# A change to a kernel

A Trainium2 kernel in raw Bass. Each change is traced through the code before it is run; then its result is given, and at the end why.

## The inputs

From the reference program:

~~~python
D_MODEL = 1024
BATCH = 1
SEQ = 256
DEPTH = 1
M_HEADS = 4
M_HEAD_DIM = 128
M_WIDTH = M_HEADS * M_HEAD_DIM
M_CONV = 4
M_CHUNK = 64
A_HEADS = 8
A_HEAD_DIM = 64
A_WIDTH = A_HEADS * A_HEAD_DIM
MOBA_BLOCK = 256
MOBA_TOPK = 3
Q_BLOCK = 64
ROPE_THETA = 10000.0
D_FF = ((8 * D_MODEL + 3 * 256 - 1) // (3 * 256)) * 256
N_MOD = 6
IN_SPLITS = (M_WIDTH, M_WIDTH, M_WIDTH, M_WIDTH, M_HEADS, M_HEADS, A_WIDTH, A_WIDTH, A_WIDTH, D_MODEL, D_MODEL)
D_IN = 4 * M_WIDTH + 2 * M_HEADS + 3 * A_WIDTH + 2 * D_MODEL
F_GATE_OFFSET = 4 * M_WIDTH + M_HEADS
RMS_EPS = 1e-6
POOL_WINDOWS = (2, 4, 8, 16)
N_POOL_GROUPS = len(POOL_WINDOWS)
POOL_GROUP_DIM = D_MODEL // 8
POOL_WIDTH = N_POOL_GROUPS * POOL_GROUP_DIM
SSD_WIDTH = D_MODEL
SSD_HEAD_DIM = 64
SSD_HEADS = SSD_WIDTH // SSD_HEAD_DIM
SSD_GROUPS = 2
HEADS_PER_GROUP = SSD_HEADS // SSD_GROUPS
SSD_STATE = 128
SSD_CONV = 4
SSD_CHUNK = 128
CONV_DIM = SSD_WIDTH + 2 * SSD_GROUPS * SSD_STATE
PEER_HEADS = 8
D_KEY = 256
def setup_inputs(seed=0):
    out = dict(first_inputs(seed))
    for name, value in second_inputs(seed + 1).items():
        if name != "x":
            out[name + "_2"] = value
    return out
def setup_inputs(seed=0):
    import zlib
    import numpy as np
    out = dict(_drawn_inputs(seed))
    spreads = {}
    factors = {'ada_b': 2.704,
     'norm1_g': 8.0,
     'norm2_g': 7.099,
     'conv_b': 64.0,
     'm_norm_g': 8.0,
     'norm_mix_2': 6.003,
     'norm_ffn_2': 22.064,
     'pool_b_2': 8.0,
     'pool_scale_2': 3.61,
     'conv_b_2': 21.836,
     'd_skip_2': 200.0,
     'ssd_norm_2': 36.118,
     'norm_final_2': 25.711}
    for name, (base, spread) in spreads.items():
        noise = np.random.default_rng([zlib.crc32(name.encode()), seed]).standard_normal(out[name].shape)
        drawn = base * np.exp(spread * noise) if base else spread * noise
        out[name] = jnp.asarray(drawn.astype(out[name].dtype))
    for name, factor in factors.items():
        out[name] = (out[name] * factor).astype(out[name].dtype)
    return out
~~~

## The kernel

This version passes the check below. Parts that the changes do not touch are left out, as marked.

~~~python
from contextlib import ExitStack, contextmanager
import concourse.bass as bass
from concourse import mybir
F32 = mybir.dt.float32
F32R = mybir.dt.float32r
I32 = mybir.dt.int32
U32 = mybir.dt.uint32
ALU = mybir.AluOpType
ACT = mybir.ActivationFunctionType
AX = mybir.AxisListType
P = 128
T = 256
NT = T // P
D = 1024
KC = D // P
# ... lines 16 to 37 left out
TOK_BLOCKS = 4
# ... lines 39 to 93 left out
    before = {c: c.n for c in per}
# ... lines 95 to 103 left out
        self.eng, self.sem, self.count = eng, sem, Count()
# ... lines 105 to 132 left out
def two_mixers_program(nc, x, c, c_2, pos, cols_in, bias_tok, pool_w, keys, ada, ada2, gates, tok, feat, proj,
                       wout, gateup, down, dt, win2, wout2, query, expert_down, expert_up, out):
    with ExitStack() as ctx:
# ... lines 136 to 138 left out
        def sem(name):
            if name not in sems:
                sems[name] = ctx.enter_context(nc.semaphore(name))
            return sems[name]
        psA = ctx.enter_context(nc.psum_tensor("psA", [P, BANKS, 512], F32))
# ... lines 144 to 160 left out
        ones = sb("ones", [P, P])
# ... lines 162 to 165 left out
        scale_cols = sb("scale_cols", [P, 2, KC])
        eps = sb("eps", [P, 1])
        late = sb("late", [P, 2304])
        taken = [0]
        def part(tensor, at, *shape):
            n = 1
            for s in shape:
                n *= s
            v = tensor[:, at:at + n]
            names = "abcd"[:len(shape)]
            if len(shape) > 1:
                v = v.rearrange(f"p ({' '.join(names)}) -> p {' '.join(names)}",
                                **{k: s for k, s in zip(names[1:], shape[1:])})
            return v
        def temp(*shape):
            at = taken[0]
            n = 1
            for s in shape:
                n *= s
            taken[0] += n
            assert taken[0] <= 32768, taken[0]
            return part(arena, at, *shape)
        ADA_SLOTS = 4
        ada_ring = temp(ADA_SLOTS, D)
        c_row = temp(2, D)
        BIAS_AT = taken[0]
        bias_rows = temp(2048)
        bias_hi, bias_lo = [at_place(n, ARENA + BIAS_AT + at, 512, F32R)[:, :]
# ... lines 194 to 199 stand in the diff
        v_tok = temp(NT, 512)
        v_ext = temp(NT, MH, MD + 1)
        xn = temp(KC, T)
        qkT = temp(2, 4, T)
        convT = temp(2 * MH, T)
        probs = temp(AH, 3 * P)
        probsT = temp(AH, 3 * P)
        trig = temp(4, NT, 32)
        assert taken[0] <= 32768
        y_tok = part(arena, 2 * KC * T, NT, D)
        nd = part(arena, ADA_SLOTS * D + 2 * D, NT * MH, MD + 1)
        TOKS_AT = ADA_SLOTS * D + 2 * D + 2048 + Z_N * T
        def split_in(name, at, n):
            return [at_place(name + k, ARENA + at + i * n * T, n * T, F32R)[:, :].rearrange("p (k t) -> p k t", t=T)
                    for i, k in enumerate(("_hi", "_lo"))]
        yaT = part(arena, TOKS_AT, 4, T)
        ymT = part(arena, TOKS_AT + 1024, MH, T)
        PROBS_AT = TOKS_AT + 2048 + 1024 + NT * MH * (MD + 1) + 2048 + 2048 + 2048
        y_hi, y_lo = split_in("y", PROBS_AT - 2048, 8)
        mw = part(xn.rearrange("p a b -> p (a b)"), 0, MH, 3 * P)
        F_AT = ADA_SLOTS * D + 2 * D + 2048
        fT = part(arena, F_AT, FC, T)
        f_hi, f_lo = [at_place(n, ARENA + at, FC * T, F32R)[:, :].rearrange("p (k t) -> p k t", t=T)
                      for n, at in (("f_hi", F_AT + FC * T), ("f_lo", TOKS_AT + 2048 + 1024 + 1032 + 2048))]
        assert F_AT + 2 * FC * T <= TOKS_AT + 2048 + 1024 + 1032
        after = ADA_SLOTS * D + 2 * D
        keysT = part(arena, after, 16, NK)
        z2T = part(arena, after + 2048, 24, T)
# ... lines 228 to 232 left out
        xs_tok = part(arena, at, NT, D)
        at += NT * D
# ... lines 235 to 253 left out
        mix_hi, mix_lo = split_in("mix", ADA_SLOTS * D + 4096, MIXC)
# ... lines 255 to 289 left out
        pick_a = part(late, 256, NT * QH, TOPK)
        pick_b = part(late, 512, NT * QH, TOPK)
        idx = part(late, 768, NT * QH, 2, TOPK)
        picked = part(late, 1280, 3, NT * QH * TOPK)
        picksT = part(late, 0, 3, T)
        work = part(spare, 0, NT, 2, NK)
        work2 = part(spare, 512, NT, NK)
        i16 = part(spare, 768, NT, 3, TOPK).bitcast(U32)
        v16 = part(spare, 864, NT, 2, TOPK)
        cand = part(spare, 1024, NT, TOPK, TOPK)
        cand2 = part(spare, 1536, NT, TOPK * TOPK)
        pick_ab = part(rinv, 0, NT * QH, TOPK).bitcast(U32)
        pick_u = part(mask_st, 0, NT * QH, TOPK).bitcast(U32)
        GROUPS = 2
        hot = part(spare, 0, GROUPS, 2, GROUP, NK)
        pick_ps = psD[:, IOTA_BANK, 0:T].rearrange("p (a k) -> p a k", k=TOPK)
        iota_ps = psD[:, IOTA_BANK, T:T + NK]
        def col(name, j=0, n=1, parts=P):
            a, w = COLS[name]
            assert j + n <= w
            return cols[0:parts, a + j:a + j + n]
        def sel(h, heads):
            return ident[0:heads, h:h + 1].broadcast_to([heads, P])
        raw_full = [sem(f"raw_full{s}") for s in range(SLOTS)]
        ada_full = [sem(f"ada_full{s}") for s in range(ADA_SLOTS)]
        hi_ready, lo_ready, half_used, ada_used = sem("hi_ready"), sem("lo_ready"), sem("half_used"), sem("ada_used")
        a_ready, a_drained = sem("a_ready"), sem("a_drained")
        d_ready, d_drained = sem("d_ready"), sem("d_drained")
# ... lines 318 to 329 stand in the diff
                units.n += 1
                if n >= SLOTS:
                    v = 2 * (n - SLOTS) + 2
                    sp.wait_ge(lo_ready, v if units.loop is None else units.loop * 2 + v)
                dst = raw[:, n % SLOTS * 1024:(n % SLOTS + 1) * 1024]
                if width < 1024:
                    dst = dst.rearrange("p (a n) -> p a n", n=width)
                sp.dma_start(dst, src).then_inc(raw_full[n % SLOTS], 16)
            def load_ada(src):
                n = adas.n
                adas.n += 1
                if n >= ADA_SLOTS:
                    sp.wait_ge(ada_used, adas.value(ADA_SLOTS))
                sp.dma_start(ada_ring[:, n % ADA_SLOTS, :], src).then_inc(ada_full[n % ADA_SLOTS], 16)
            def stream(src, n, beside=None):
                turns, rest = divmod(n, 4)
                with repeat(sp, turns, {units: 4, adas: 4} if beside else {units: 4}) as i:
                    for j in range(4):
                        load(src(i * 4 + j))
                        if beside:
                            load_ada(beside(i * 4 + j))
                for j in range(turns * 4, n):
                    load(src(j))
            tok_chunks = tok.rearrange("(b q) p n -> p b q n", b=TOK_BLOCKS)
            for kc in range(KC):
                load_ada(ada[kc])
                load_ada(ada[KC + kc])
                load(tok_chunks[:, 0:2, kc // 2, kc % 2 * 512:kc % 2 * 512 + 512], 512)
# ... lines 358 to 365 left out
            for u in range(Z_N):
# ... lines 367 to 369 left out
                if u == 12:
                    sp.dma_start(c_row[:, 1, :], c_2.broadcast_to([P, D])).then_inc(sem("c_in"), 16)
# ... lines 372 to 396 left out
            sp.wait_ge(d_drained, D_AT["down"] + 4)
            sp.dma_start(pool_wt, pool_w[:, :, :]).then_inc(sem("pool_w_in"), 16)
            sp.dma_start(keysT, keys[:, :, :]).then_inc(sem("keys_in"), 16)
# ... lines 400 to 406 left out
            for k in range(KC // 2):
                sp.wait_ge(sem("y_ready"), 2 * k + 2)
                sp.dma_start(out[:, 2 * k:2 * k + 2, :], mT[:, 2 * k:2 * k + 2, :]).then_inc(sem("out_stored"), 16)
            sp.wait_ge(sem("out_stored"), 16 * (KC // 2))
        @block.gpsimd
        def _(pool):
# ... lines 413 to 422 left out
            nc.gpsimd.memset(ones[:, :], 1.0).then_inc(sem("consts"), 1)
            halves = Count()
            def lower_weights(n_units):
                for _ in range(2 * n_units):
                    n = halves.n
                    halves.n += 1
                    pool.wait_ge(hi_ready, halves.value())
                    s = n % SLOTS
                    nc.gpsimd.tensor_tensor(w_lo[:, s * HALF:(s + 1) * HALF], raw[:, n % 8 * HALF:(n % 8 + 1) * HALF],
                                            w_hi[:, s * HALF:(s + 1) * HALF].bitcast(F32),
                                            ALU.subtract).then_inc(lo_ready, 1)
            def sum_heads():
                for k in range(1, KC // 2):
                    pool.wait_ge(sem("y_squares"), k + 1)
                    own(nc.gpsimd.tensor_tensor(xn2[:, 0:2, :], xn2[:, 0:2, :], xn2[:, 2 * k:2 * k + 2, :], ALU.add))
                nc.gpsimd.tensor_tensor(xn2[:, 0, :], xn2[:, 0, :], xn2[:, 1, :], ALU.add).then_inc(sem("y_sums"), 1)
            for first, n in ((0, DVE_FIRST), (DVE_LAST, MIX_FIRST + 2 - DVE_LAST),
                             (MIX_FIRST + 2, UNITS - DVE_LOWERS - MIX_FIRST - 2)):
                halves.n = 2 * first
                if first == MIX_FIRST + 2:
                    sum_heads()
                elif first:
                    pool.wait_ge(lo_ready, halves.n)
                lower_weights(n % 4)
                with repeat(pool, n // 4, {halves: 8}):
                    lower_weights(4)
        @block.scalar
        def _(act):
            A = Empty(act, psA, a_ready, a_drained)
            own = Own(act, sem("act_own"))
# ... lines 453 to 458 stand in the diff
            halves = Count()
            def next_stage():
                next_stage.n += 1
            next_stage.n = 0
            def split_half():
                n = halves.n
                halves.n += 1
                if n >= SLOTS:
                    act.wait_ge(half_used, halves.value(SLOTS) + next_stage.n)
                if n % 2 == 0:
                    at = 16 * (n // 8 + 1)
                    act.wait_ge(raw_full[n // 2 % SLOTS], at if halves.loop is None else halves.loop * 2 + at)
                nc.scalar.copy(w_hi[:, n % SLOTS * HALF:(n % SLOTS + 1) * HALF],
                               raw[:, n % 8 * HALF:(n % 8 + 1) * HALF]).then_inc(hi_ready, 1)
            def split(n_units=1):
                for _ in range(2 * n_units):
                    split_half()
            def table_of_roots():
                nc.scalar.activation(one_root, eps[:, 0:1], ACT.Sqrt)
            def square(src, sq, j, n, ready, signal):
                act.wait_ge(*ready)
                nc.scalar.activation(sq[:, j:j + n, :], src[:, j:j + n, :], ACT.Square,
                                     scale=D ** -0.5).then_inc(sem(signal), 1)
            def squares(src, sq, ready, signal="sq_ready"):
                for k in range(KC // 2):
                    square(src, sq, 2 * k, 2, ready(k), signal)
            def roots_of(name):
                if name == "ssq_both":
                    A.count.n += 1
                    act.wait_ge(a_ready, A_AT[name] + 1)
                    b = psA[:, A_AT[name] % BANKS, :]
                    sums = b[:, 0:2 * NT].rearrange("p (t c) -> p c t", c=2)
                    nc.scalar.activation(roots[:, 0, :], sums[:, 0, :], ACT.Sqrt,
                                         bias=eps[:, 0:1]).then_inc(sem("x_roots"), 1)
                    nc.scalar.activation(roots[:, 1, :], sums[:, 1, :], ACT.Sqrt,
                                         bias=eps_both).then_inc(sem("roots"), 1)
                else:
                    A.free(nc.scalar.activation(rms[:, :], A.bank()[:, 0:T], ACT.Sqrt, bias=eps[:, 0:1]))
            def norm_modulated(name, sq, shifts, ready=None):
                if ready:
                    squares(xT[:, :, :], sq, ready)
                roots_of(name)
                for j in range(KC):
                    norm_modulated.n += 1
                    act.wait_ge(sem("xn_ready"), norm_modulated.n)
                    nc.scalar.activation(h_hi[:, j, :], sq[:, j, :], ACT.Identity, bias=shifts[:, j:j + 1],
                                         scale=1.0).then_inc(sem("h_hi"), 1)
            norm_modulated.n = 0
            act.wait_ge(sem("eps_set"), 1)
            for k in range(KC // 2):
# ... lines 509 to 521 stand in the diff
            act.wait_ge(sem("angles"), 1)
            nc.scalar.activation(trig[:, 0:2, :, :], trig[:, 0:2, :, :], ACT.Sin).then_inc(sem("trig"), 1)
            def first_h(j):
                act.wait_ge(ada_used, 2 * j + 2)
                nc.scalar.activation(scale_cols[:, 0, j:j + 1], mods[:, 0, KC + j:KC + j + 1], ACT.Identity,
                                     bias=scale_b[:, j:j + 1], scale=col("norm1", j))
                own(nc.scalar.activation(mods[:, 0, j:j + 1], mods[:, 0, j:j + 1], ACT.Identity,
                                         bias=col("ada_b", j), scale=1.0))
                act.wait_ge(sem("x_inverted"), j + 1)
                own(nc.scalar.activation(xn[:, j, :], xn[:, j, :], ACT.Identity, bias=mods[:, 0, j:j + 1],
                                         scale=scale_cols[:, 0, j:j + 1]))
                nc.scalar.copy(h_hi[:, j, :], xn[:, j, :]).then_inc(sem("h_hi"), 1)
            act.wait_ge(sem("scale_b"), 1)
            for j in range(0, KC, 2):
                split(1)
                first_h(j)
# ... lines 538 to 543 stand in the diff
                nc.scalar.activation(r_e[0:n, :], r_abs[0:n, :], ACT.Exp, scale=-1.0).then_inc(sem("row_exp"), 1)
                if between:
                    between()
                act.wait_ge(sem("row_u"), k + 1)
                nc.scalar.activation(r_l[0:n, :], r_u[0:n, :], ACT.Ln).then_inc(sem("row_ln"), 1)
            split(1)
            for t in range(NT):
                A.free(nc.scalar.copy(v_tok[:, t, :], A.bank()))
            split(5)
            for t in range(NT):
                A.free(nc.scalar.copy(v_ext[:, t, :, 0:MD], A.bank().rearrange("p (h d) -> p h d", h=MH)))
            A.count.n += 1
            def qk_bias(j):
                split(1)
                at = D_AT["qk"] + j
                act.wait_ge(d_ready, at + 1)
                b = psD[:, at % BANKS, :]
                nc.scalar.activation(b[:, T:2 * T], b[:, 0:T], ACT.Identity,
                                     bias=col("b_feat", j)).then_inc(sem("qk_biased"), 1)
            split(1)
            qk_bias(0)
            log1p_exp(0, lambda: qk_bias(1))
            for j in range(2, 7):
                qk_bias(j)
            act.wait_ge(sem("m_rows"), 1)
            nc.scalar.activation(r_e[0:MH, :], r_t[0:MH, :], ACT.Exp, scale=-1.0).then_inc(sem("exp_m"), 1)
            qk_bias(7)
            def m_silu(first):
                for j in range(first, first + 4):
                    act.wait_ge(d_drained, D_AT["qk"] + j + 1)
                    nc.scalar.activation(convT[:, j, :], convT[:, j, :], ACT.Silu,
# ... lines 575 to 596 left out
            def upper_ym():
                for j in range(MH):
                    act.wait_ge(d_drained, D_AT["ymT"] + j + 1)
                    nc.scalar.copy(y_hi[:, j, :], ymT[:, j, :]).then_inc(sem("y_hi"), 1)
# ... lines 601 to 607 left out
            for u in range(8, Z_N):
# ... lines 609 to 611 left out
                if u in BESIDE_Z:
                    step, first = BESIDE_Z[u]
                    for j in range(first, first + 2):
                        b = A.bank()
                        if step == "qkT":
                            A.free(nc.scalar.copy(qkT[:, j % 2, j // 2, :], b[:, 0:T]))
                        elif step == "probsT":
                            A.free(nc.scalar.copy(probsT[:, j, :], b[:, 0:3 * P]))
                        else:
                            nc.scalar.copy(y_hi[:, MH + j, :], b[:, 0:T])
                            A.free(nc.scalar.copy(yaT[:, j, :], b[:, 0:T]))
# ... lines 623 to 626 left out
            c_to_banks()
            next_stage()
            def upper_m(j):
                act.wait_ge(d_drained, D_AT["proj"] + 2 * j + 2)
                nc.scalar.copy(h_hi[:, j, :], mT[:, j, :]).then_inc(sem("m_hi"), 1)
# ... lines 632 to 637 left out
            table_of_roots()
# ... lines 639 to 644 left out
            def f_upper(j):
                act.wait_ge(d_drained, j + (D_AT["up"] + 1))
                nc.scalar.copy(f_hi[:, j, :], fT[:, j, :]).then_inc(sem("f_hi"), 1)
            def gate(j):
                split(2)
                A.free(nc.scalar.activation(fT[:, j, :], A.bank()[:, 0:T], ACT.Silu))
# ... lines 651 to 659 left out
            for at, n, src in ((0, T, mask_st[:, :]), (T, P, mask_st[:, 0:P])):
                nc.scalar.copy(mask_r[:, at:at + n], src).then_inc(sem("decay_consts"), 1)
            nc.scalar.copy(ident_r, ident[:, :]).then_inc(sem("decay_consts"), 1)
            for at in (0, P, 2 * P):
                nc.scalar.copy(u_rows[0:LOW_ROWS + SH, at:at + P],
# ... lines 665 to 669 left out
            table_of_roots()
# ... lines 671 to 677 left out
            def xbc_silu(j):
                act.wait_ge(d_drained, D_AT["xbc"] + j + 1)
                nc.scalar.activation(xbcT[:, j, :], xbcT[:, j, :], ACT.Silu,
# ... lines 681 to 685 left out
            for at, n in ((0, 0), (T, P)):
                nc.scalar.copy(u_rows[0:SH, at:at + T - n], r_u[0:SH, n:T]).then_inc(sem("u_upper"), 1)
# ... lines 688 to 691 left out
            for j in range(KC):
                if j < KC - 1:
                    split(1)
                A.free(nc.scalar.activation(z2T[:, Z2_Z + j, :], A.bank()[:, 0:T], ACT.Silu))
# ... lines 696 to 699 left out
            for h in range(SH):
                if h % 2 == 0 and h // 2 < NPOOL:
                    A.free(nc.scalar.copy(z2T[:, Z2_POOL + h // 2, :], A.bank()[:, 0:T]))
# ... lines 703 to 710 left out
            def upper_mix(j):
                nc.scalar.copy(mix_hi[:, j, :], mixT[:, j, :]).then_inc(sem("mix_hi"), 1)
# ... lines 713 to 716 left out
            table_of_roots()
# ... lines 718 to 733 left out
            for j in range(2 * QH):
# ... lines 735 to 738 left out
                A.free(nc.scalar.copy(xn2[:, j % 4, :], b[:, 0:T]))
# ... lines 740 to 744 left out
            with repeat(act, EARLY // 4, {A.count: 4, halves: 8}) as i:
                for j in range(4):
                    activate(U[:, i * 4 + j, :])
                    nc.scalar.copy(U[:, i * 4 + (j + P - LATE), :], ones[:, :].unsqueeze(1).broadcast_to([P, 2, P]))
# ... lines 749 to 757 left out
            for j in range(P - LATE + EARLY, P, 2):
                nc.scalar.copy(arena[:, j * T:(j + 2) * T],
                               ones[:, :].unsqueeze(1).broadcast_to([P, 4, P])).then_inc(sem("last_ones"), 1)
# ... lines 761 to 767 left out
            def u_upper(j, slot):
                nc.scalar.copy(u_hi[:, slot, :], U[:, j, :]).then_inc(sem("u_hi"), 1)
# ... lines 770 to 782 left out
            for h in range(2):
                act.wait_ge(sem("y_banks"), 2 * h + 1)
                nc.scalar.copy(y_tok[:, 0, h * HALF:(h + 1) * HALF], psA[:, 2 * h, :]).then_inc(sem("y_first"), 1)
# ... lines 786 to 788 left out
        def _(dve):
# ... lines 790 to 798 left out
            def ada_block(which, j, c=None):
                n = ada_n.n
                ada_n.n += 1
                s = n % ADA_SLOTS
                at = 16 * (n // ADA_SLOTS + 1)
                dve.wait_ge(ada_full[s], at if ada_n.loop is None else ada_n.loop * 4 + at)
                V.scalar_tensor_tensor(out=ada_ring[:, s, :], in0=ada_ring[:, s, :], scalar=1.0,
                                       in1=c_row[:, which, :] if c is None else c, op0=ALU.mult, op1=ALU.mult,
                                       accum_out=mods[:, which, bass.ds(j, 1)]).then_inc(ada_used, 1)
# ... lines 808 to 816 left out
            def ada_bias(which, lo, hi, bias, blocks):
                dve.wait_ge(ada_used, blocks)
# ... lines 819 to 841 left out
            def norm_modulated(name, xn_, gain, shift):
# ... lines 843 to 854 left out
                if name == "ssq_both":
                    dve.sem_inc(a_drained, 1)
# ... lines 857 to 867 left out
                own(V.tensor_scalar(trig[:, 3, :, :], trig[:, 3, :, :], MAGIC, -MAGIC, ALU.add, ALU.add))
                for n, piece in enumerate(TWO_PI):
                    own(V.scalar_tensor_tensor(out=r, in0=trig[:, 3, :, :], scalar=-piece, in1=ang if n == 0 else r,
                                               op0=ALU.mult, op1=ALU.add))
                if quarter:
                    own(V.tensor_scalar(r, r, 1.5707963267948966, None, ALU.add))
                last = V.tensor_scalar(r, r, PI_BELOW, -PI_BELOW, ALU.min, ALU.max)
                if k == 0:
                    own(last)
            last.then_inc(sem("angles"), 1)
            V.scalar_tensor_tensor(out=scale_b, in0=col("ada_b", KC, KC), scalar=1.0, in1=col("norm1", 0, KC),
                                   op0=ALU.add, op1=ALU.mult).then_inc(sem("scale_b"), 1)
            rows = slice(0, TOK_BLOCKS)
            V.tensor_copy(block_r[rows, :], ident[rows, 0:TOK_BLOCKS]).then_inc(sem("bias_lo"), 1)
            dve.wait_ge(sem("bias_hi"), 1)
            V.tensor_tensor(bias_lo[rows, :], bias_rows[rows, 0:512], bias_hi[rows, :].bitcast(F32),
                            ALU.subtract).then_inc(sem("bias_lo"), 1)
            for k in range(2):
                dve.wait_ge(sem("x_squares"), 2 * k + 2)
                own(V.tensor_tensor(xn[:, 4 * k:4 * k + 2, :], xn[:, 4 * k:4 * k + 2, :],
                                    xn[:, 4 * k + 2:4 * k + 4, :], ALU.add))
            own(V.tensor_tensor(xn[:, 0:2, :], xn[:, 0:2, :], xn[:, 4:6, :], ALU.add))
            V.tensor_tensor(xn[:, 0, :], xn[:, 0, :], xn[:, 1, :], ALU.add).then_inc(sem("x_sums"), 1)
            def inverted(j):
                V.tensor_tensor(xn[:, j, :], xT[:, j, :], rinv[:, :], ALU.mult).then_inc(sem("x_inverted"), 1)
            def first_h_lo(j):
                dve.wait_ge(sem("h_hi"), j + 1)
                lower(h_lo[:, j, :], xn[:, j, :], h_hi[:, j, :], "h_lo")
# ... lines 896 to 908 stand in the diff
            norm_modulated.n = KC
            dve.wait_ge(sem("trig"), 1)
            Dr.count.n += 1
            for b in range(2):
                for t in range(NT):
                    bank = Dr.bank()
                    turned = bank.rearrange("p (g d) -> p g d", d=32)
                    dst = toks[:, t, b * 512:(b + 1) * 512]
                    cos, sin = [trig[:, z, t, :].unsqueeze(1).broadcast_to([P, 16, 32]) for z in range(2)]
                    V.tensor_tensor(dst.rearrange("p (g d) -> p g d", d=32), turned, cos, ALU.mult)
                    own(V.tensor_tensor(turned, turned, sin, ALU.mult))
                    d, s = [v.rearrange("p (h z d) -> p z h d", z=2, d=32) for v in (dst, bank)]
# ... lines 921 to 926 stand in the diff
            b = psA[:, A_AT["gates"] % BANKS, :]
            own(V.tensor_scalar(r_i[0:MH, :], b[0:MH, 0:T], col("b_i", parts=MH), None, ALU.add))
            own(V.tensor_scalar(r_f[0:MH, :], b[32:32 + MH, 0:T], col("b_f", parts=MH), None, ALU.add))
            dve.sem_inc(a_drained, 1)
            def log1p_exp(k, n, beside=None):
                V.scalar_tensor_tensor(out=r_abs[0:n, :], in0=r_f[0:n, :], scalar=-1.0, in1=r_f[0:n, :],
                                       op0=ALU.mult, op1=ALU.max).then_inc(sem("row_abs"), 1)
                dve.wait_ge(sem("row_exp"), k + 1)
                V.tensor_scalar(r_u[0:n, :], r_e[0:n, :], 1.0, None, ALU.add).then_inc(sem("row_u"), 1)
                if beside:
                    beside()
                dve.wait_ge(sem("row_u"), k + 1)
                own(V.tensor_scalar(r_t[0:n, :], r_u[0:n, :], -1.0, None, ALU.add))
                own(V.tensor_tensor(r_t[0:n, :], r_e[0:n, :], r_t[0:n, :], ALU.subtract))
                own(V.reciprocal(r_abs[0:n, :], r_u[0:n, :]))
                own(V.tensor_tensor(r_t[0:n, :], r_t[0:n, :], r_abs[0:n, :], ALU.mult))
                dve.wait_ge(sem("row_ln"), k + 1)
                own(V.tensor_tensor(r_l[0:n, :], r_l[0:n, :], r_t[0:n, :], ALU.add))
            def conv_pair(j, dst, weights, at, biased=None):
                w = COLS[weights][0]
                banks = []
                for k in range(2):
                    b = Dr.bank()
                    if biased is not None:
                        dve.wait_ge(biased, j + k + 1)
                    banks.append(b[:, at:at + T])
                for back in range(CONV):
                    for k in range(2):
# ... lines 955 to 984 left out
            dve.sem_inc(sem("m_cols"), 1)
            for h in range(AH):
# ... lines 987 to 991 left out
                if h % 2 == 1:
                    ada_block(0, h // 2 + 19)
# ... lines 994 to 996 left out
            for h in range(MH):
# ... lines 998 to 1000 left out
                dve.sem_inc(sem("m_args"), 1)
                if h % 2 == 1:
                    ada_block(0, h // 2 + 23)
# ... lines 1004 to 1014 left out
            for j in range(2):
                ada_block(0, 25 + j)
            for h in range(MH):
# ... lines 1018 to 1025 left out
                if h == 1:
                    for j in range(2):
                        ada_block(0, 27 + j)
# ... lines 1029 to 1037 left out
            ada_block(0, 29)
            dve.wait_ge(sem("m_rms"), 1)
            own(V.reciprocal(m_stat[:, 4, :], m_stat[:, 3, :]))
            V.tensor_tensor(nd[:, :, 0:MD], nd[:, :, 0:MD],
                            m_stat[:, 4, :].unsqueeze(2).broadcast_to([P, NT * MH, MD]),
# ... lines 1043 to 1048 left out
            ada_block(0, 30)
# ... lines 1050 to 1061 left out
            dve.wait_ge(sem("c_banks"), 4)
            for j in range(KC):
# ... lines 1064 to 1069 left out
                if 1 <= j < 4:
                    ada_block(0, j + 30, c_banks)
# ... lines 1072 to 1086 left out
            for j in range(KC):
# ... lines 1088 to 1091 left out
                if j < 6:
                    ada_block(0, j + 34, c_banks)
# ... lines 1094 to 1115 left out
            for j in range(FC):
                lower_weights()
                if 2 <= j:
                    ada_block(1, j - 2)
                lower_weights()
                up_chunk(j, j > 0)
                if j >= 2 and j % 2 == 1:
                    ada_block(1, j // 2 + 19)
# ... lines 1124 to 1126 left out
            for j in range(20):
                if j < 18:
                    ada_block(*((0, j + 40) if j < 8 else (1, j + 22)))
# ... lines 1130 to 1166 left out
            for j in range(4):
                t, side = divmod(j, 2)
                heads = slice(side * SH // 2, (side + 1) * SH // 2)
                Dr.free(V.tensor_tensor(
                    xs_tok[:, t, side * 512:(side + 1) * 512].rearrange("p (h d) -> p h d", d=SP),
                    Dr.bank().rearrange("p (h d) -> p h d", d=SP),
                    s_cols[:, 1, t, heads].unsqueeze(2).broadcast_to([P, SH // 2, SP]), ALU.mult))
            for g in range(SG):
                Dr.free(V.tensor_copy(cbT[:, g, :], Dr.bank()[:, 0:3 * P]), settle=True)
            def ssd_weights(j):
# ... lines 1177 to 1179 left out
                V.tensor_tensor(w, w, cbT[:, g, :].unsqueeze(1).broadcast_to([P, 2, 3 * P]),
# ... lines 1181 to 1231 left out
            dve.sem_inc(a_drained, 2)
            residual_all(mods[:, 1, 2 * KC:3 * KC])
            norm_modulated("ssq_ffn", xn2, scale_cols[:, 1, :], mods[:, 1, 3 * KC:4 * KC])
            for j in range(2 * QH):
                Dr.free(V.tensor_copy(scores[:, :, j, :], Dr.bank()[:, 0:NT * NK].rearrange("p (t n) -> p t n", t=NT)),
                        settle=j == 2 * QH - 1)
                if j % 2 == 0:
                    ada_block(1, j // 2 + 40)
            ada_bias(1, 5, 6, "ada_b2", 96)
            own(V.tensor_tensor_scan(iota_k, ones[:, :], mask_ts[:, 0:P], -1.0, ALU.add, ALU.max))
            def step(fn):
                for t in range(NT):
                    dve.wait_ge(own.sem, own.count.value(1))
                    dve.sem_inc(sem("top_steps"), 1)
# ... lines 1246 to 1254 left out
            with repeat(dve, QH, {own.count: NT * 20}) as h:
# ... lines 1256 to 1260 left out
                step(lambda t: V.tensor_tensor(cand[:, t, :, :],
                                               v16[:, t, 0, :].unsqueeze(2).broadcast_to([P, TOPK, TOPK]),
                                               v16[:, t, 1, :].unsqueeze(1).broadcast_to([P, TOPK, TOPK]), ALU.add))
# ... lines 1264 to 1269 left out
            for z in range(2):
# ... lines 1271 to 1273 left out
                for i in range(TOPK):
                    last = V.scalar_tensor_tensor(out=eq[:, i, :, :], in0=pick_ps, scalar=float(i),
                                                  in1=idx[:, :, z, i:i + 1].broadcast_to([P, NT * QH, TOPK]),
# ... lines 1277 to 1280 left out
            V.tensor_tensor(gates, top_v, top_v[:, :, 0:1].broadcast_to([P, NT * QH, TOPK]),
# ... lines 1282 to 1285 left out
            V.tensor_tensor(gates, gates, rsums.unsqueeze(2).broadcast_to([P, NT * QH, TOPK]),
# ... lines 1287 to 1291 left out
            def one_hots(t):
# ... lines 1293 to 1297 left out
                V.tensor_tensor(first, iota_ps.unsqueeze(1).broadcast_to([P, GROUP, NK]),
                                picksT[:, 0, bass.ds(t, GROUP)].unsqueeze(2).broadcast_to([P, GROUP, NK]),
# ... lines 1300 to 1360 left out
        def _(pe):
            A = Fill(pe, psA, a_ready, a_drained)
            Dr = Fill(pe, psD, d_ready, d_drained)
            mm = nc.tensor.matmul
# ... lines 1365 to 1377 left out
            def product(o, w, m, start, stop, opens=False):
                first = mm(o, w[0], m[0], start=start, stop=False, skip_group_check=True)
                if opens:
                    begun(first)
                mm(o, w[0], m[1], start=False, stop=False, skip_group_check=True)
                return mm(o, w[1], m[0], start=False, stop=stop, skip_group_check=True)
            def inverse_rows(o, diag, signal, n):
                for t in range(NT):
                    pe.wait_ge(sem(signal), n + t + 1)
                    last = mm(o[:, t * P:(t + 1) * P], ones[:, :], diag[:, t, :], start=True, stop=True)
                return last
            def ssq(src):
                b = A.bank()
                for j in range(KC):
# ... lines 1392 to 1394 left out
                    last = mm(b[:, 0:T], ones[:, :], src[:, j, :], start=j == 0, stop=j == KC - 1)
                A.full(last)
            def ssq_both(src, weights, between):
                b = A.bank()
                for j in range(KC):
# ... lines 1400 to 1402 left out
                    for t in range(NT):
                        last = mm(b[:, 2 * t:2 * t + 2], src[:, j, t * P:(t + 1) * P], weights[:, j, :],
# ... lines 1405 to 1424 left out
            def keep_clock(bank, n):
                for _ in range(n):
                    mm(bank[:, T:T + P], ones[:, :], ident[:, :], start=True, stop=True)
            def two_units(R0, R1, banks, rhs, ready):
                n = halves.n
                halves.n += 4
                def product_of(u, j):
# ... lines 1432 to 1438 left out
                    first = mm(o, w[0], m[0], start=j == 0, stop=False, skip_group_check=True)
                    second = mm(o, w[0], m[1], start=False, stop=False, skip_group_check=True)
                    third = mm(o, w[1], m[0], start=False, stop=j == KC - 1, skip_group_check=True)
# ... lines 1442 to 1476 left out
                        n = 4 * h + k
                        done = product(banks[n // 2][:, (n % 2) * T:(n % 2 + 1) * T],
                                       [part_[:, k * P:(k + 1) * P] for part_ in w], rhs,
                                       start=first and n % 2 == 0, stop=last, opens=k == 0)
                        if last and n % 2 == 1:
                            R.full(done)
            def row_blocks(n, rhs, ready, behind_first=None):
                banks = [Dr.bank() for _ in range(BANKS)]
                def one(k, first=False, last=False):
                    pe.wait_ge(*ready(k))
                    row_unit(banks, [part_[:, k, :] for part_ in rhs], first, last, Dr)
                one(0, first=True)
                if behind_first:
                    behind_first()
                turns, rest = divmod(n - 2, 4)
                with repeat(pe, turns, {halves: 8}) as i:
                    for j in range(4):
                        one(i * 4 + (j + 1))
                for j in range(rest):
                    one(turns * 4 + 1 + j)
                one(n - 1, last=True)
                stage_ends()
            pe.wait_ge(sem("consts"), 1)
            h_parts = (h_hi, h_lo)
            def tok_bank(R, block):
                b = R.bank()
                rows = slice(0, TOK_BLOCKS)
                for part_ in (bias_hi, bias_lo):
# ... lines 1505 to 1510 stand in the diff
            banks = [[tok_bank(Dr, 0) for _ in range(NT)], [tok_bank(Dr, 1)]] + banks
            pe.wait_ge(sem("x_sums"), 1)
            Dr.full(mm(ssq_bank[:, 0:T], ones[:, :], xn[:, 0, :], start=True, stop=True))
            banks[1].append(tok_bank(Dr, 1))
            def tok_half(block, kc):
                w = half()
                for t in range(NT):
                    last = product(banks[block][t], [part_[:, kc, t * P:(t + 1) * P] for part_ in h_parts], w,
                                   start=False, stop=kc == KC - 1, opens=t == 0)
                    if kc == KC - 1:
                        (Dr if block < 2 else A).full(last)
            for kc in range(KC):
# ... lines 1523 to 1529 stand in the diff
            unit(A, h_parts)
            columns(Dr, 2 * MH, h_parts, ends=False)
            def gate_cols():
                pe.wait_ge(sem("exp_m"), 1)
                b = Dr.bank()
                for k, src in ((0, r_i), (1, r_e)):
                    for t in range(NT):
                        at = (k * NT + t) * MH
                        last = nc.tensor.transpose(b[:, at:at + MH], src[0:MH, t * P:(t + 1) * P],
                                                   ident[0:MH, 0:MH])
                Dr.full(last)
            def turn_qk(j):
                pe.wait_ge(d_drained, D_AT["tok_qk"] + 2 * NT)
                b = A.bank()
                z, pr = j % 2, j // 2
                for t in range(NT):
                    last = nc.tensor.transpose(b[:, t * P:(t + 1) * P],
                                               toks[:, t, z * 512 + pr * P:z * 512 + (pr + 1) * P], ident[:, :])
                A.full(last)
            def attn_scores(h):
                pe.wait_ge(a_drained, MIXER_BANKS["qkT", 2 * (h // 2) + 1] + 1)
                lo = (h % 2) * AD
                q, k = qkT[lo:lo + AD, 0, h // 2, :], qkT[lo:lo + AD, 1, h // 2, :]
                b = Dr.bank()
                mm(b[:, 0:P], q[:, 0:P], k[:, 0:P], start=True, stop=True)
                Dr.full(mm(b[:, P:3 * P], q[:, P:T], k[:, 0:T], start=True, stop=True))
            def m_decay(h):
                pe.wait_ge(sem("neg_m"), 1)
                b = Dr.bank()
                Dr.full(mm(b[:, 0:T], sel(h, MH), r_f[0:MH, :], start=True, stop=True))
            def m_scores(h):
# ... lines 1561 to 1563 left out
                mm(b[:, 0:T], k[:, 0:P], q, start=True, stop=True)
                Dr.full(mm(b[:, T:3 * P], k[:, P:T], q[:, P:T], start=True, stop=True))
# ... lines 1566 to 1571 left out
            def attn_out(pr):
                b = A.bank()
                for z in range(2):
# ... lines 1575 to 1577 left out
                    mm(o[:, 0:T], v_tok[:, 0, h * AD:(h + 1) * AD], probsT[:, h, 0:T],
                       start=True, stop=False, skip_group_check=True)
                    last = mm(o[:, P:T], v_tok[:, 1, h * AD:(h + 1) * AD], probsT[:, h, T:3 * P],
                              start=False, stop=True, skip_group_check=True)
                A.full(last)
            def m_out(h):
# ... lines 1584 to 1586 left out
                mm(b[:, 0:MD + 1], mw[:, h, 0:P], v_ext[:, 0, h, :], start=True, stop=True)
                mm(b[:, MD + 1:2 * (MD + 1)], mw[:, h, P:T], v_ext[:, 0, h, :], start=True, stop=False)
                Dr.full(mm(b[:, MD + 1:2 * (MD + 1)], mw[:, h, T:3 * P], v_ext[:, 1, h, :], start=False, stop=True))
# ... lines 1590 to 1624 left out
            mm(b[:, 0:T], ones[:, :], xn[:, 0, :], start=True, stop=False)
            pe.wait_ge(sem("x_squared"), KC)
            A.full(mm(b[:, 0:T], ones[:, :], xn[:, KC - 1, :], start=False, stop=True))
# ... lines 1628 to 1654 left out
            def cb(g):
# ... lines 1656 to 1658 left out
                mm(b[:, 0:T], bs_[:, 0:P], cs_, start=True, stop=True)
                Dr.full(mm(b[:, T:3 * P], bs_[:, P:T], cs_[:, P:T], start=True, stop=True))
# ... lines 1661 to 1667 left out
            def ssd_decay(h):
                b = A.bank()
                rows = slice(0, LOW_ROWS + SH)
                mm(b[:, 0:3 * P], picks_r[rows, h:h + 1].broadcast_to([LOW_ROWS + SH, P]), u_rows[rows, :],
                   start=True, stop=False, skip_group_check=True)
                A.full(mm(b[:, 0:3 * P], ident_r, mask_r, start=False, stop=True, skip_group_check=True))
            def ssd_pair(j):
                pe.wait_ge(sem("ssd_w"), j + 1)
                b = Dr.bank()
                for z in range(2):
# ... lines 1678 to 1680 left out
                    mm(o[:, 0:T], xs_tok[:, 0, h * SP:(h + 1) * SP], w[:, 0:T], start=True, stop=False,
                       skip_group_check=True)
                    last = mm(o[:, P:T], xs_tok[:, 1, h * SP:(h + 1) * SP], w[:, T:3 * P], start=False, stop=True,
# ... lines 1684 to 1700 left out
            for g in range(NPOOL):
                pe.wait_ge(sem("pooled"), g + 1)
                b = Dr.bank()
                Dr.full(mm(b[:, 0:T], pool_wt[:, g, :], (pool_b, pool_a)[g % 2][:, g, 16:PADDED],
                           start=True, stop=True))
            def ssq_heads():
                b = A.bank()
                pe.wait_ge(sem("y_sums"), 1)
                A.full(mm(b[:, 0:T], ones[:, :], xn2[:, 0, :], start=True, stop=True))
# ... lines 1710 to 1712 left out
            def key_scores(j):
                pe.wait_ge(a_drained, A_AT["query"] + j + 1)
                b = Dr.bank()
                for t in range(NT):
                    last = mm(b[:, t * NK:(t + 1) * NK], xn2[:, j % 4, t * P:(t + 1) * P], keysT[:, j, :],
# ... lines 1718 to 1738 left out
            def spread(_):
# ... lines 1740 to 1749 left out
                for k in range(GROUP):
                    last = mm(b[:, k * NK:(k + 1) * NK], h[:, 0, k, :], h[:, 1, k, :], start=True, stop=True)
# ... lines 1752 to 1786 left out
def kernel(**inputs):
# ... lines 1788 to 1794 left out
    def columns(w):
        n = w.shape[1] // P
        return np.ascontiguousarray(w.reshape(KC, P, n, P).transpose(2, 1, 0, 3)).reshape(n, P, D)
    def padded(at):
        out = np.zeros((D, P), f32)
# ... lines 1800 to 1806 left out
    tok = np.ascontiguousarray(tok.reshape(4, 4, 2, P, 512).transpose(0, 1, 3, 2, 4)).reshape(16, P, D)
    w_gate, w_up = a["w_gate"][0], a["w_up"][0]
    gate_up = np.stack([w_gate.reshape(D, FC, P), w_up.reshape(D, FC, P)], axis=2).reshape(D, 2 * FF)
# ... lines 1810 to 1812 left out
    down = np.ascontiguousarray(down.transpose(1, 3, 2, 0)).reshape(P, P, D)
    keys = np.stack([a["sub_keys1_2"][0], a["sub_keys2_2"][0]], axis=1)
    half = np.arange(32, dtype=f32) / f32(32)
    per_part = {
# ... lines 1817 to 1826 left out
        "inv_freq": np.broadcast_to(np.power(f32(10000.0), -half).astype(f32), (P, 32)),
# ... lines 1828 to 1831 left out
    arrays = {
# ... lines 1833 to 1836 left out
        "bias_tok": np.stack([b_in[s] for s in tok_cols]),
# ... lines 1838 to 1841 left out
        "ada": np.ascontiguousarray(a["ada_w"][0].T).reshape(48, P, D),
        "ada2": np.ascontiguousarray(a["w_ada_2"][0].T).reshape(48, P, D),
# ... lines 1844 to 1848 left out
        "down": a["w_down"][0].reshape(FC, P, D),
        "win2": columns(win2),
        "wout2": a["w_out_2"][0].reshape(MIXC, P, D),
        "query": columns(a["w_query_2"][0]),
        "expert_down": down,
        "expert_up": a["expert_up_2"][0].reshape(P, P, D),
# ... lines 1855 to 1862 left out
    return np.ascontiguousarray(y.transpose(1, 0, 2).reshape(D, T).T)[None]
~~~

## The check

Each version is built for the chip and then run in the instruction-level simulator with its race detector on. The run must end, and the outputs must be finite and agree with the reference within bounds. A version can fail by a data race, a semaphore race, a deadlock, NaN or inf, wrong values, a read of memory that it has not written, or a refusal by the build. The simulator fills memory that was never written with NaN and refuses most reads of bytes that still belong to an earlier tile. The race detector takes semaphore waits and drains, with what follows from them, as order. Queue order serves between TensorE's matmuls and transposes, except in the row-tile case below; on another engine it does not order a compute instruction's write after an earlier compute instruction's read, whatever the distance. It also counts as data races, when nothing orders them, two engines on one PSUM bank and 32-partition quadrant, reads included; two matmuls from different row tiles of one tiling mode into one bank and quadrant; and two Pool instructions in which different Q7 cores both read or both write the same 16 partitions, the cores being counted from each operand's start partition. A wait on an engine's compute instruction covers its earlier compute instructions. Most reads of SBUF or PSUM bytes last written under another tensor's name are refused, padding included.

## Change 1, to the kernel above

~~~diff
--- before.py
+++ after.py
@@ -194,6 +194,7 @@
                             for n, at in (("bias_hi", 512), ("bias_lo", 1024))]
         block_r = at_place("block_r", ARENA + BIAS_AT + 1536, TOK_BLOCKS, F32R)[:, :]
         scale_b = bias_rows[:, 1540:1540 + KC]
+        c_one = c_row[0:1, 1, :]
         c_banks = psA[:, 2:4, :].rearrange("p b n -> p (b n)")
         zT = temp(Z_N, T)
         toks = temp(NT, 2 * 512)
@@ -318,12 +319,12 @@
         block = ctx.enter_context(nc.Block())
         @block.sync
         def _(sp):
+            sp.dma_start(c_one, c[:, :]).then_inc(sem("c_in"), 16)
             sp.dma_start(pos_i[:, :], pos[:, :]).then_inc(sem("pos_in"), 16)
+            sp.dma_start(bias_rows[0:TOK_BLOCKS, 0:512], bias_tok[:, :]).then_inc(sem("bias_in"), 16)
             sp.dma_start(cols[:, :], cols_in[:, :]).then_inc(sem("cols_in"), 16)
             for z in range(2):
                 sp.dma_start(xT[:, 4 * z:4 * z + 4, :], x[:, 4 * z:4 * z + 4, :]).then_inc(sem(f"x_in{z}"), 16)
-            sp.dma_start(c_row[:, 0, :], c.broadcast_to([P, D])).then_inc(sem("c_in"), 16)
-            sp.dma_start(bias_rows[0:TOK_BLOCKS, 0:512], bias_tok[:, :]).then_inc(sem("bias_in"), 16)
             units, adas = Count(), Count()
             def load(src, width=1024):
                 n = units.n
@@ -453,6 +454,8 @@
             def silu_c(k):
                 act.wait_ge(sem("c_in"), 16 * (k + 1))
                 nc.scalar.activation(c_row[:, k, :], c_row[:, k, :], ACT.Silu).then_inc(sem("c_act"), 1)
+            act.wait_ge(sem("c_in"), 16)
+            nc.scalar.activation(c_one, c_one, ACT.Silu).then_inc(sem("c_one"), 1)
             act.wait_ge(sem("bias_in"), 16)
             rows = slice(0, TOK_BLOCKS)
             nc.scalar.copy(bias_hi[rows, :], bias_rows[rows, 0:512]).then_inc(sem("bias_hi"), 1)
@@ -509,13 +512,11 @@
                 act.wait_ge(sem(f"x_in{k // 2}"), 16)
                 nc.scalar.activation(xn[:, 2 * k:2 * k + 2, :], xT[:, 2 * k:2 * k + 2, :], ACT.Square,
                                      scale=D ** -0.5).then_inc(sem("x_squares"), 1)
-            act.wait_ge(sem("c_in"), 16)
-            own(nc.scalar.activation(c_row[:, 0, :], c_row[:, 0, :], ACT.Silu))
+            table_of_roots()
             def c_to_banks():
                 for k in range(2):
                     nc.scalar.copy(c_banks[:, k * 512:(k + 1) * 512],
                                    c_row[:, 0, k * 512:(k + 1) * 512]).then_inc(sem("c_banks"), 1)
-            c_to_banks()
             act.wait_ge(d_ready, D_AT["ssq1"] + 1)
             nc.scalar.activation(rms[:, :], psD[:, D_AT["ssq1"] % BANKS, 0:T], ACT.Sqrt,
                                  bias=eps[:, 0:1]).then_inc(d_drained, 1)
@@ -538,6 +539,10 @@
                 split(1)
                 first_h(j + 1)
                 split(1)
+            act.wait_ge(ada_used, 2 * KC)
+            for k in range(2):
+                own(nc.scalar.copy(c_row[:, 0, k * 512:(k + 1) * 512], c_banks[:, k * 512:(k + 1) * 512]))
+            act.sem_inc(sem("c_kept"), 1)
             def log1p_exp(k, between=None):
                 n = MH if k == 0 else SH
                 act.wait_ge(sem("row_abs"), k + 1)
@@ -896,13 +901,13 @@
             dve.wait_ge(sem("c_banks"), 2)
             for j in range(KC):
                 ada_block(0, j, c_banks)
+                if j >= 1:
+                    first_h_lo(j - 1)
+                ada_block(0, KC + j, c_banks)
                 if j == 0:
                     dve.wait_ge(d_drained, D_AT["ssq1"] + 1)
                     own(V.reciprocal(rinv[:, :], rms[:, :]))
                     inverted(0)
-                else:
-                    first_h_lo(j - 1)
-                ada_block(0, KC + j, c_banks)
                 if j < KC - 1:
                     inverted(j + 1)
             first_h_lo(KC - 1)
@@ -921,6 +926,7 @@
                     own(V.tensor_tensor(d[:, 0, :, :], d[:, 0, :, :], s[:, 1, :, :], ALU.subtract))
                     Dr.free(V.tensor_tensor(d[:, 1, :, :], d[:, 1, :, :], s[:, 0, :, :], ALU.add), settle=True)
             own(V.memset(r_s[0:SH, :], 0.0))
+            dve.wait_ge(sem("c_kept"), 1)
             for j in range(3):
                 ada_block(0, 2 * KC + j)
             dve.wait_ge(a_ready, A_AT["gates"] + 1)
@@ -1505,6 +1511,10 @@
                     mm(b, block_r[rows, block:block + 1].broadcast_to([TOK_BLOCKS, P]), part_[rows, :],
                        start=part_ is bias_hi, stop=False, skip_group_check=True)
                 return b
+            pe.wait_ge(sem("c_one"), 1)
+            for k in range(2):
+                mm(c_banks[:, k * 512:(k + 1) * 512], ones[0:1, :], c_one[:, k * 512:(k + 1) * 512],
+                   start=True, stop=True).then_inc(sem("c_banks"), 1)
             pe.wait_ge(sem("bias_lo"), 2)
             ssq_bank = Dr.bank()
             banks = [[tok_bank(A, 2) for _ in range(NT)]]
@@ -1523,7 +1533,7 @@
                 pe.wait_ge(sem("h_lo"), kc + 1)
                 for block in ((2, 0, 1) if kc % 2 else (0, 1, 2)):
                     tok_half(block, kc)
-            pe.wait_ge(ada_used, 2 * KC)
+            pe.wait_ge(sem("c_kept"), 1)
             banks.append([tok_bank(A, 3) for _ in range(NT)])
             for kc in range(KC):
                 tok_half(3, kc)
~~~

### Trace

1. The hunks, in order.
 - Names: `c_one = c_row[0:1, 1, :]`, one partition, 1024 fp32, in `arena`.
 - SP: first DMA is now `c` to `c_one`, `c_in` +16; the `bias_rows` DMA moves up; the broadcast DMA into `c_row[:, 0, :]` goes.
 - ACT start: Silu in place on `c_one`, semaphore `c_one` +1.
 - ACT after the squares: the Silu of `c_row[:, 0, :]` and the first `c_to_banks()` go; `table_of_roots()` comes.
 - ACT after the `first_h` loop: wait `ada_used` 16, two copies from `c_banks` (psA banks 2, 3) to `c_row[:, 0, :]`, then `c_kept` +1.
 - DVE: `first_h_lo(j - 1)` stays in front of `ada_block(0, KC + j)`; for j = 0 the reciprocal and `inverted(0)` move behind it.
 - DVE: wait `c_kept` before `ada_block(0, 2 * KC + j)`.
 - PE: wait `c_one`, two matmuls into `c_banks`, each `c_banks` +1.
 - PE: the wait before block 3's banks changes from `ada_used` 16 to `c_kept` 1.

2. Operands of the DMA and Silu. The removed line was `c.broadcast_to([P, D])` and the new one indexes `c[:, :]`; a [1, 1024] source meets a [1, 1024] destination. ACT waits `c_in` 16, so the full increment of the only DMA then issued has arrived. Only partition 0 of `c_row[:, 1, :]` is written, and only partition 0 is read. All of it stays under the name of `arena`.

3. PE broadcast. `ones[0:1, :]` is the stationary operand, K = 1, M = 128; `c_one[:, k*512:...]` is moving, N = 512 fp32. The output is 2048 bytes per partition, exactly bank 2 for k = 0 and bank 3 for k = 1, which agrees with the Trainium skill's PSUM rule of one bank per matmul. Both matmuls have start and stop set, so nothing old is added. Is `ones` written? `pe.wait_ge(sem("consts"), 1)` stands above, and the `ones` memset carries `consts` +1. Lines 413 to 422, which could hold another increment of it, are left out; the printed increment is the one the wait names. Row tile: both operands start at partition 0, as do the bias matmuls' four rows, so no second row tile enters banks 2 and 3.

4. Count of `c_banks`. PE gives 2; DVE waits 2 before the loop, so both matmuls have ended. The removed ACT call gave the same 2. The later `c_to_banks()` before `next_stage()` adds 2, and DVE waits 4 before its second set. Could ACT's later increments meet the wait for 2? ACT passes `ada_used` 16 first, which comes from DVE instructions behind that wait, so the two are ordered and the values are distinct.

5. Count of `c_in`. The second DMA, at u == 12, raises it to 32, and `silu_c(1)` waits 32. Could it be in flight while ACT still waits for 16, or overwrite `c_one` while PE reads it? SP's `load_ada` from block 4 on waits `ada_used`, and DVE's increments follow its wait for `c_banks` 2, hence both PE reads, hence ACT's Silu and its wait. The write is ordered after every use of `c_one`.

6. DVE loop by hand. j = 0: blocks 0 and 8 raise `ada_used` to 2; then wait `d_drained` for ssq1, reciprocal under `own`, `inverted(0)`, `inverted(1)`. ACT's sqrt needs PE's ssq1 and DVE's `x_sums`, both earlier than the loop, so the moved wait does not depend on a later DVE step.
 j = 1: block 1, `first_h_lo(0)` waits `h_hi` 1; ACT's `first_h(0)` needs `ada_used` 2 and `x_inverted` 1, both given. Then block 9, `inverted(2)`.
 j = 4: block 4, `first_h_lo(3)` needs `h_hi` 4, whose ACT step needs `ada_used` 8 and `x_inverted` 4; both were given by the end of trip 3. Block 12 follows.
 j = 7: block 7, `first_h_lo(6)` waits `h_hi` 7, block 15 gives `ada_used` 16; after the loop `first_h_lo(7)` waits `h_hi` 8. The load order `ada[kc]`, `ada[KC + kc]` still matches 0, 8, 1, 9, and so on.
 WAR on `xn[:, 0, :]`: PE's read ends before `d_ready`, ACT's sqrt before `d_drained`; the wait still precedes `inverted(0)`.

7. Does ACT's wait for `ada_used` 16 close a cycle? The loop has four trips of three `split(1)`: 12 units, 24 halves. PE uses 8 × 3 = 24 halves for blocks 0, 1 and 2 before its `c_kept` wait, so all of these are split before ACT waits. DVE's block 15 needs only `h_hi` 7, already issued by ACT. SP's last ada loads wait for earlier `ada_used` values. ACT then raises `c_kept`; PE goes on to block 3, whose halves ACT splits afterwards.
 DVE's own `c_kept` wait lies behind the rotary step, which of PE's blocks needs only 0 and 1; PE fills those before it waits. No cycle is found.

8. Banks 2 and 3 over time. The first two `tok_bank(A, 2)` calls take psA banks 0 and 1; the next two A banks, for block 3, are 2 and 3. PE's old wait for DVE's reads is gone; does `c_kept` cover both readers? ACT waits `ada_used` 16, the end of all 16 DVE reads, before its copies. Each copy is under `own`. `Own`'s body is left out, but `own(V.reciprocal(rinv...))` is followed directly by a reader of `rinv`, and `own` on `mods` in `first_h` by an ACT reader, so `own` holds the engine until completion. `act.sem_inc` therefore follows finished copies. PE writes banks 2 and 3 only after that; while ACT copies, DVE reads psD and PE writes banks 0, 1 and psD. No shared bank.

9. `c_row[:, 0, :]` readers. No printed line reads it between the DMA's old place and `c_kept`: DVE's 16 blocks pass `c_banks`. The first default-`c` block is `ada_block(0, 2 * KC)`, right behind the new wait; the later `c_to_banks()` reads on ACT after `own`. All 128 partitions are filled, since the matmul wrote 128 rows.

10. `table_of_roots()` reads `eps` after `eps_set`, waited on earlier, and writes `one_root`, whose definition is left out. The function is defined above the call, so the name exists. Whether its bytes serve something else at that moment cannot be seen. The removed `own` on the Silu guarded only `c_to_banks()`, which is removed too.

11. The moved bias DMA has its own `bias_in`, and `bias_rows` has no earlier reader. ACT waits for `c_in` and then `bias_in`, neither dependent on ACT.

12. Weighing. The values are the same: Silu of c, multiplied by 1.0 and summed over one row. The riskiest new access is block 3's PE write to banks 2 and 3, closed by `pe.wait_ge(sem("c_kept"), 1)` with ACT's `act.wait_ge(ada_used, 2 * KC)` behind it. What remains is the unseen place of `one_root` and of the `consts` increments. The forecast is a pass.

Verdict before the run: it passes the check (chance of passing: 87 in 100).

### Result

The version passed the check.

## Why change 1 passed

A near version failed with a data race:

~~~text
PsumBankConflict: PSUM bank conflict (core 0): Activation READ(psA) and the earlier DVE READ(psA) both use PSUM bank 2, partitions 0-31, and nothing orders them: the earlier instruction is DVE instruction #54 and engine Activation is only synchronized with DVE instructions through #50.
[cut]
~~~

From that version to this one:

~~~diff
--- before.py
+++ after.py
@@ -540,8 +540,8 @@
                 first_h(j + 1)
                 split(1)
-                if j == 4:
-                    for k in range(2):
-                        own(nc.scalar.copy(c_row[:, 0, k * 512:(k + 1) * 512], c_banks[:, k * 512:(k + 1) * 512]))
-                    act.sem_inc(sem("c_kept"), 1)
+            act.wait_ge(ada_used, 2 * KC)
+            for k in range(2):
+                own(nc.scalar.copy(c_row[:, 0, k * 512:(k + 1) * 512], c_banks[:, k * 512:(k + 1) * 512]))
+            act.sem_inc(sem("c_kept"), 1)
             def log1p_exp(k, between=None):
                 n = MH if k == 0 else SH
@@ -1534,5 +1534,4 @@
                 for block in ((2, 0, 1) if kc % 2 else (0, 1, 2)):
                     tok_half(block, kc)
-            pe.wait_ge(ada_used, 2 * KC)
             pe.wait_ge(sem("c_kept"), 1)
             banks.append([tok_bank(A, 3) for _ in range(NT)])
~~~

The weak place is psA banks 2 and 3. The sixteen `ada_block(…, c_banks)` instructions read them on DVE, then ACT copies them to `c_row[:, 0, :]`, then PE writes block 3 there. ACT is kept off DVE's reads by `act.wait_ge(ada_used, 2 * KC)`: each DVE block increments `ada_used`, so 16 means all have ended. `first_h(7)` in the loop has already waited for the same value, 2 * 7 + 2 = 16, so the place of the copies behind the loop is what counts. The copies run under `own`, `act.sem_inc(sem("c_kept"), 1)` follows them, and PE waits `c_kept` before `tok_bank(A, 3)`, so one semaphore covers both readers.

The near version copied inside the loop at `j == 4`, after `first_h(5)`. ACT had then passed only `ada_used` 2 * 5 + 2 = 12, leaving four DVE reads unordered. The message agrees: ACT's read of bank 2 meets DVE #54 while ACT is synchronized only through #50. The message does not name the line of #54, but after the twelfth block the four `ada_block` reads are the only printed DVE reads of psA before DVE's own `c_kept` wait, so #54 is one of them. PE was safe there through its own `ada_used` 16 wait, which `c_kept` now implies.

The deciding rule is in the message and the check: two engines on one bank and quadrant, reads included. The Trainium skill's PSUM page says the same of the chip: a ScalarE read with a VectorE read raised the collision on 20 of 20 executes. This kernel on a chip: not run.

The trace in hindsight. The forecast was right. Step 8 decided it, by "ACT waits `ada_used` 16, the end of all 16 DVE reads, before its copies"; the near version made its copies before any ACT wait for 16, which came only afterwards in `first_h(7)`. Step 12 named PE's block 3 write as riskiest but cited the same ACT line behind it. The recounts hold: 16 DVE blocks; 4 × 3 = 12 units or 24 halves before ACT's wait; 8 × 3 = 24 halves before PE's. Step 8 inferred `own` from its uses, and steps 3 and 10 left open the `consts` increments and `one_root`, all on left-out lines; the pass settles these doubts for the simulator.

To carry over. When a copy out of a PSUM bank is added on one engine while another engine still reads that bank in a loop, check that the copy waits for the loop's last read, since reads by two engines on one bank and quadrant collide too.
